# A change to a kernel

A Trainium2 kernel in Tile. Each change is traced through the code before it is run; then its result is given, and at the end why.

## The inputs

From the reference program:

~~~python
D_MODEL = 2048
BATCH = 1
SEQ = 512
DEPTH = 1
HEAD_DIM = 64
RWKV_WIDTH = 3 * D_MODEL // 8
POOL_WIDTH = D_MODEL // 4
SB_WIDTH = D_MODEL - RWKV_WIDTH - POOL_WIDTH
D_MIX = RWKV_WIDTH + POOL_WIDTH + SB_WIDTH
RWKV_HEADS = RWKV_WIDTH // HEAD_DIM
SB_HEADS = SB_WIDTH // HEAD_DIM
DECAY_RANK = 64
ICLR_RANK = 64
POOL_WINDOWS = (2, 4, 8, 16)
POOL_GROUPS = len(POOL_WINDOWS)
POOL_GROUP_WIDTH = POOL_WIDTH // POOL_GROUPS
SB_BLOCK = 128
RMS_EPS = 1e-6
GN_EPS = 64e-5
A_COLS = 4 * RWKV_WIDTH + DECAY_RANK + ICLR_RANK
B_COLS = 2 * POOL_WIDTH
C_COLS = 4 * SB_WIDTH
IN_COLS = A_COLS + B_COLS + C_COLS
kernel_name = "hymba_rwkv7_pool_stickbreak"
_first_inputs = setup_inputs
_narrow_inputs = setup_inputs
~~~

The reference program's inputs, by name, type and shape:

~~~text
x: float32 [1, 512, 2048]
norm_g: float32 [1, 2048]
w_in: float32 [1, 2048, 7296]
mu_a: float32 [1, 3200]
w_up: float32 [1, 64, 768]
w0: float32 [1, 768]
a_up: float32 [1, 64, 768]
a0: float32 [1, 768]
k_k: float32 [1, 768]
k_a: float32 [1, 768]
r_k: float32 [1, 12, 64]
gn_g: float32 [1, 768]
gn_b: float32 [1, 768]
pool_w: float32 [1, 4, 128, 128]
pool_scale: float32 [1, 512]
qn_g: float32 [1, 64]
kn_g: float32 [1, 64]
w_out: float32 [1, 2048, 2048]
~~~

## The kernel

This version passes the check below.

~~~python
import math
from contextlib import ExitStack
import concourse.bass as bass
import concourse.tile as tile
from concourse import mybir
from concourse._compat import with_exitstack
F32 = mybir.dt.float32
F32R = mybir.dt.float32r
AF = mybir.ActivationFunctionType
ALU = mybir.AluOpType
P = 128
D = 2048
T = 512
HD = 64
C = 64
NC_ = T // C
KT = D // P
NPAIR = 6
NPOOL = 4
WINDOWS = (2, 4, 8, 16)
RMS_EPS = 1e-6
GN_EPS = 64e-5
V_G = 0
V_MU = 16
V_W0 = 41
V_A0 = 47
V_KK = 53
V_KA = 59
V_RK = 65
V_GNG = 71
V_GNB = 77
V_PS = 83
V_QN = 87
V_KN = 88
NV = 89
K_ID = 0
K_ONE = 128
K_STRICT = 256
K_INCL = 320
K_ICNT = 384
K_UNIT = 448
NK = 449
NFIRST = 3
BANKS = {"pj": 2, "g": 3, "c": 2, "y": 1}
MARGIN = 1.5
TIGHT = 0.05
AHEAD = 300
EVACUATE = 25
DL = 4.0
def tile_order():
    tiles = [("wdad", 0)]
    for p in range(NPAIR):
        tiles += [("k", p), ("r", p), ("v", p), ("ga", p)]
        tiles += [("cq", p), ("ck", p), ("cv", p), ("cg", p)]
    for g in range(NPOOL):
        tiles += [("pu", g), ("pg", g)]
    return tiles
def tile_column(kind, i):
    rw, dec, pool = 768, 64, 512
    a_cols = 4 * rw + 2 * dec
    base = {
        "r": 0, "k": rw, "v": 2 * rw, "ga": 3 * rw, "wdad": 4 * rw,
        "pu": a_cols, "pg": a_cols + pool,
        "cq": a_cols + 2 * pool, "ck": a_cols + 2 * pool + rw,
        "cv": a_cols + 2 * pool + 2 * rw, "cg": a_cols + 2 * pool + 3 * rw,
    }[kind]
    return base + i * P
TILES = tile_order()
TILE_INDEX = {t: n for n, t in enumerate(TILES)}
MU_TILES = [t for t in TILES if t[0] in ("wdad", "k", "r", "v", "ga")]
MU_INDEX = {t: n for n, t in enumerate(MU_TILES)}
Y_TILE = {("a", i): i for i in range(6)} | {("b", i): 6 + i for i in range(4)} | {("c", i): 10 + i for i in range(6)}
class Pace:
    def __init__(self):
        self.now = 0.0
        self.ready = {}
        self.read = {}
        self.busy = {"dve": [], "act": [], "pool": []}
        self.slots = {}
        self.queue = 0.0
    @staticmethod
    def key(a):
        return a.tensor.name if hasattr(a, "tensor") else a.name
    @staticmethod
    def free(a):
        n = 1
        for e in a.shape[1:]:
            n *= e
        return n
    def place(self, eng, at, cost):
        q = self.busy[eng]
        i, t = 0, at
        for i, (b, e) in enumerate(q):
            if e <= t:
                continue
            if t + cost <= b:
                q.insert(i, (t, t + cost))
                break
            t = e
        else:
            q.append((t, t + cost))
        del q[:-80]
        return t + cost
    def cost(self, eng, f, out, ins):
        n = self.free(out)
        if eng == "act":
            return 0.2 + n * 0.00083
        if eng == "pool":
            if f in ("memset", "affine_select"):
                return 0.05 + n * 0.0011
            return 0.08 + n * (0.0028 if f == "tensor_scalar" else 0.0033)
        if f in ("tensor_scalar", "tensor_copy", "memset") and not any(self.key(a) in self.read_psum for a in ins):
            n *= 0.5
        return 0.065 + n * 0.00104
    read_psum = frozenset()
    def record(self, eng, f, out, ins):
        at = self.now
        for a in ins:
            at = max(at, self.ready.get(self.key(a), 0.0))
        end = self.place(eng, at, self.cost(eng, f, out, ins))
        self.ready[self.key(out)] = end + 0.12
        for a in ins:
            k = self.key(a)
            self.read[k] = max(self.read.get(k, 0.0), end)
    def matmul(self, out, lhsT, rhs):
        n = self.free(rhs)
        m = self.free(lhsT)
        if rhs.dtype == F32R:
            c = max(n / 2400.0, m * 0.00083)
        else:
            c = max(4 * max(n, 64) / 2400.0, 0.214 if m > 64 else 0.1) * (0.6 if m <= 64 or rhs.shape[0] <= 64 else 1.0)
        self.now += c + 0.004
        self.ready[self.key(out)] = self.now + 0.28
    def transfer(self, out, src):
        at = max(self.now, self.ready.get(self.key(src), 0.0))
        if at < self.now + 1.0:
            at = self.queue = max(at, self.queue) + 0.45
        self.ready[self.key(out)] = at + DL
    def bank(self, tag, bufs, nm):
        q = self.slots.setdefault(tag, [])
        if len(q) >= bufs:
            q.remove(min(q, key=lambda k: self.read.get(k, 1e9)))
        q.append(nm)
    def bank_at(self, tag, bufs):
        q = self.slots.get(tag, [])
        if len(q) < bufs:
            return 0.0
        return min(self.read.get(k, 1e9) for k in q)
class Timed:
    def __init__(self, engine, eng, pace):
        self.engine, self.eng, self.pace = engine, eng, pace
    def __getattr__(self, f):
        call = getattr(self.engine, f)
        if f == "preload_act_table_set":
            return call
        def issue(*args, **kw):
            aps = [a for a in list(args) + list(kw.values()) if hasattr(a, "shape")]
            out = kw["out"] if "out" in kw else args[0]
            ins = [a for a in aps if a is not out]
            if f != "memset":
                self.pace.record(self.eng, f, out, ins)
            return call(*args, **kw)
        return issue
@with_exitstack
def hybrid_trunk_kernel(ctx: ExitStack, tc: tile.TileContext, x, xT, w_in, w_out, vecs, consts, up_w, pool_w, out, tap=None):
    nc = tc.nc
    pace = Pace()
    pe = nc.tensor
    dve, act, pool = Timed(nc.vector, "dve", pace), Timed(nc.scalar, "act", pace), Timed(nc.gpsimd, "pool", pace)
    def dma(out, in_, queue=nc.sync):
        pace.transfer(out, in_)
        queue.dma_start(out=out, in_=in_)
    cp = ctx.enter_context(tc.tile_pool(name="cp", bufs=1))
    hp = ctx.enter_context(tc.tile_pool(name="hp", bufs=1))
    wp = ctx.enter_context(tc.tile_pool(name="wp", bufs=2))
    yp = ctx.enter_context(tc.tile_pool(name="yp", bufs=1))
    rp = ctx.enter_context(tc.tile_pool(name="rp", bufs=1))
    ap = ctx.enter_context(tc.tile_pool(name="ap", bufs=1))
    tp = ctx.enter_context(tc.tile_pool(name="tp", bufs=13))
    dr = ctx.enter_context(tc.tile_pool(name="dr", bufs=2, space=bass.MemoryType.DRAM))
    ps = ctx.enter_context(tc.tile_pool(name="ps", bufs=1, space=bass.MemoryType.PSUM))
    uid = [0]
    def name(s):
        uid[0] += 1
        return f"{s}_{uid[0]}"
    TW = T + 16
    def tmpr(s="tr"):
        return tp.tile([P, TW], F32R, tag="t", name=name(s))[:, 0:T]
    def tmp(s="t", cols=T):
        return tp.tile([P, TW], F32, tag="t", name=name(s))[:, 0:cols]
    def bank(tag, s):
        t = ps.tile([P, 512], F32, tag=tag, bufs=BANKS[tag], name=name(s))
        pace.bank(tag, BANKS[tag], Pace.key(t))
        return t
    def pj():
        return bank("pj", "pj")
    def gb(s="g"):
        return bank("g", s)
    def cb(s="c"):
        return bank("c", s)
    vec = cp.tile([P, NV], F32, name="vec")
    dma(out=vec, in_=vecs)
    kon = cp.tile([P, NK], F32, name="kon")
    ident = kon[:, K_ID:K_ID + P]
    bone = kon[:, K_ONE:K_ONE + P]
    strict = kon[:, K_STRICT:K_STRICT + C]
    incl = kon[:, K_INCL:K_INCL + C]
    unit = kon[:, K_UNIT:K_UNIT + 1]
    ones_c = cp.tile([P, P], F32, name="ones_c")
    dve.memset(ones_c, 1.0)
    bone_r = cp.tile([P, P], F32R, name="bone_r")
    bmean_r = cp.tile([P, P], F32R, name="bmean_r")
    biases = cp.tile([P, 4], F32, name="biases")
    for i, b in enumerate((RMS_EPS, GN_EPS, -0.5, 0.0)):
        dve.memset(biases[:, i:i + 1], b)
    eps_rms, eps_gn, neg_half = biases[:, 0:1], biases[:, 1:2], biases[:, 2:3]
    nvec = cp.tile([P, 14], F32, name="nvec")
    def load_constants():
        dma(out=kon, in_=consts)
        dve.tensor_copy(out=bone_r, in_=bone)
        dve.tensor_scalar(bmean_r, bone, 1.0 / HD, None, ALU.mult)
        dve.tensor_scalar(nvec[:, 0:12], vec[:, V_W0:V_W0 + 12], -1.0, None, ALU.mult)
        dve.tensor_scalar(nvec[:, 12:13], vec[:, V_QN:V_QN + 1], HD ** -0.5, None, ALU.mult)
    amr_flat = rp.tile([P, NC_ * 4 * C], F32, tag="amr", name="amr")
    amr = amr_flat.rearrange("p (c a t) -> p c a t", c=NC_, a=4)
    lt = rp.tile([P, NC_, 2, C], F32, tag="lt", name="lt")
    hh = [hp.tile([P, T], F32R, tag=f"hh{k}", name=f"hh{k}") for k in range(KT)]
    hl = [hp.tile([P, T], F32R, tag=f"hl{k}", name=f"hl{k}") for k in range(KT)]
    rstd = cp.tile([P, T], F32, name="rstd")
    xsum = cp.tile([P, 2, 4], F32, name="xsum")
    warm = ps.tile([P, 512], F32, tag="pj", bufs=BANKS["pj"], name="warm")
    for _ in range(11):
        pe.matmul(warm[:, 0:P], ones_c, ones_c, start=True, stop=True)
    xk = []
    raw0 = {}
    KQ = 4
    for pl, tag, parts in ((ap, "q2", 1), (ap, "k2", 1), (ap, "w30", 1), (rp, "bk", 2), (rp, "bkt", 2), (rp, "rx", 2),
                           (rp, "uv", 2), (None, "amr", 3), (ap, "w20", 1), (ap, "w21", 1)):
        if pl is None:
            xt = amr_flat[:, 0:parts * T].rearrange("p (k t) -> p k t", k=parts)
        else:
            xt = pl.tile([P, parts, T], F32, tag=tag, name=name("x"))
        k = len(xk)
        dma(out=xt, in_=xT[k:k + parts].rearrange("k p t -> p k t"))
        xk += [xt[:, i, :] for i in range(parts)]
        for n in range(NFIRST if len(xk) > 2 else 1):
            j = n if len(xk) > 2 else len(xk) - 1
            kq = 0 if len(xk) < 4 else (len(xk) - 1) // KQ
            if (kq, j) not in raw0:
                raw0[kq, j] = tmp("fr")
                dma(out=raw0[kq, j], in_=w_in[j, :, kq * KQ * P:(kq + 1) * KQ * P])
    def load_h(k):
        g = vec[:, V_G + k:V_G + k + 1]
        act.activation(hh[k], xk[k], AF.Copy, scale=g)
        dve.scalar_tensor_tensor(hl[k], xk[k], g, hh[k].bitcast(F32), ALU.mult, ALU.subtract)
    def row_sums():
        for i in range(8):
            xs = yp.tile([P, D // 2], F32, tag="y12" if i % 2 == 0 else "y14", name=name("xs"))
            dma(out=xs, in_=x[(i // 2) * P:(i // 2 + 1) * P, (i % 2) * (D // 2):(i % 2 + 1) * (D // 2)])
            act.activation(xs, xs, AF.Square, accum_out=xsum[:, i % 2, i // 2:i // 2 + 1])
    def newton_rsqrt(ms, eps, bias, t=None):
        y0 = tmp("y0")
        act.activation(y0, ms, AF.Ln, bias=bias)
        act.activation(y0, y0, AF.Exp, scale=-0.5)
        t = tmp("nt") if t is None else t
        dve.tensor_tensor(t, y0, y0, ALU.mult)
        dve.scalar_tensor_tensor(t, ms, eps, t, ALU.add, ALU.mult)
        dve.tensor_scalar(t, t, -0.5, 1.5, ALU.mult, ALU.add)
        return y0, t
    def emit_rstd():
        rt = cp.tile([P, 3, 4], F32, name="rt")
        ms, y0, t = rt[:, 0, :], rt[:, 1, :], rt[:, 2, :]
        dve.tensor_tensor(ms, xsum[:, 0, :], xsum[:, 1, :], ALU.add)
        dve.tensor_scalar(ms, ms, 1.0 / D, RMS_EPS, ALU.mult, ALU.add)
        act.activation(y0, ms, AF.Ln)
        act.activation(y0, y0, AF.Exp, scale=-0.5)
        dve.tensor_tensor(t, y0, y0, ALU.mult)
        dve.tensor_tensor(t, ms, t, ALU.mult)
        dve.tensor_scalar(t, t, -0.5, 1.5, ALU.mult, ALU.add)
        dve.tensor_tensor(y0, y0, t, ALU.mult)
        dg = tmp("dg")
        for i in range(4):
            dve.tensor_scalar(dg[:, i * P:(i + 1) * P], ident, y0[:, i:i + 1], None, ALU.mult)
        rb = gb("rb")
        pe.matmul(rb, ones_c, dg, start=True, stop=True)
        dve.tensor_copy(out=rstd, in_=rb)
    tasks = []
    def mm(o, lhsT, rhs, start=True, stop=True):
        pe.matmul(o, lhsT, rhs, start=start, stop=stop)
        pace.matmul(o, lhsT, rhs)
    def transpose(o, src):
        pe.transpose(o, src, ident)
        pace.now += 0.11
        pace.ready[Pace.key(o)] = pace.now + 0.28
    def need(*tiles, tag=None, margin=MARGIN):
        def at():
            t = max([pace.ready.get(Pace.key(a), 0.0) for a in tiles] + [0.0])
            return margin + (max(t, pace.bank_at(tag, BANKS[tag])) if tag else t)
        return at
    def soon(*tiles):
        return need(*tiles, margin=-1.5)
    def spawn(gen):
        tasks.append([gen, lambda: 0.0])
    def pump(force=False):
        for t in list(tasks):
            while t in tasks and (force or t[1]() <= pace.now):
                try:
                    t[1] = next(t[0])
                except StopIteration:
                    tasks.remove(t)
                    break
                if t[1] is None:
                    t[1] = lambda: 0.0
                    break
    got = {}
    def split(src):
        h = tmpr("sh")[:, 0:src.shape[-1]]
        l = tmpr("sl")[:, 0:src.shape[-1]]
        act.copy(out=h, in_=src)
        dve.tensor_tensor(l, src, h.bitcast(F32), ALU.subtract)
        return h, l
    def block_sum(o, blocks, parts):
        mm(o, blocks, parts[0], True, False)
        mm(o, blocks, parts[1], False, True)
    HK = KT // 2
    def split_weights(src):
        raw = wp.tile([P, HK * P], F32, tag="raw", bufs=2, name=name("raw"))
        dma(out=raw, in_=src)
        wh = wp.tile([P, HK * P], F32R, tag="wh", name=name("wh"))
        wl = wp.tile([P, HK * P], F32R, tag="wl", name=name("wl"))
        act.copy(out=wh, in_=raw)
        dve.tensor_tensor(wl, raw, wh.bitcast(F32), ALU.subtract)
        return wh, wl
    def three(out_ps, ah, al, bh, bl, first, last):
        mm(out_ps, ah, bh, first, False)
        pump()
        mm(out_ps, ah, bl, False, False)
        pump()
        mm(out_ps, al, bh, False, last)
        pump()
    stream = []
    for n in range(NFIRST, len(TILES)):
        for half in range(2):
            stream.append(w_in[n, :, half * HK * P:(half + 1) * HK * P])
    first_out = len(stream)
    for n in range(4):
        for kk in range(KT // 2):
            stream.append(w_out[n, kk])
    fetched = {}
    def fetch(i):
        if i < len(stream) and i not in fetched:
            with tc.high_priority(offset=AHEAD if i > 1 else 60):
                fetched[i] = split_weights(stream[i])
    def weights(i):
        fetch(i)
        fetch(i + 1)
        return fetched.pop(i)
    def project(n):
        o = pj()
        for half in range(2):
            wh, wl = weights(2 * (n - NFIRST) + half)
            for j in range(HK):
                k = half * HK + j
                sl = slice(j * P, (j + 1) * P)
                three(o, wh[:, sl], wl[:, sl], hh[k], hl[k], k == 0, k == KT - 1)
        return o
    def scaled(o):
        u = tmp("u")
        with tc.high_priority(offset=EVACUATE):
            dve.tensor_tensor(u, o, rstd, ALU.mult)
        return u
    def shifted(o, n, dst=None):
        mu = vec[:, V_MU + MU_INDEX[TILES[n]]:V_MU + MU_INDEX[TILES[n]] + 1]
        u = tmp("u", T + 1)
        pool.memset(u[:, 0:1], 0.0)
        with tc.high_priority(offset=EVACUATE):
            dve.tensor_tensor(u[:, 1:], o, rstd, ALU.mult)
        d = tmp("d")
        pool.tensor_tensor(d, u[:, :T], u[:, 1:], ALU.subtract)
        s = dst if dst is not None else d
        dve.scalar_tensor_tensor(s, d, mu, u[:, 1:], ALU.mult, ALU.add)
        return s
    def sigmoid(src, bias=None, post=None):
        e = tmp("e")
        if bias is None:
            act.activation(e, src, AF.Exp, scale=-1.0)
        else:
            act.activation(e, src, AF.Exp, scale=-1.0, bias=bias)
        pool.tensor_scalar(e, e, 1e18, None, ALU.min)
        act.activation(e, e, AF.Ln, bias=1.0)
        if post is None:
            act.activation(e, e, AF.Exp, scale=-1.0)
        else:
            act.activation(e, e, AF.Exp, scale=-1.0, bias=post)
        return e
    yt = {}
    ypair = {}
    def ytile(branch, i):
        n = Y_TILE[(branch, i)]
        if n >= 12:
            if n - n % 2 not in ypair:
                ypair[n - n % 2] = yp.tile([P, 2 * T], F32, tag=f"y{n - n % 2}", name=f"y{n - n % 2}")
            yt[n] = ypair[n - n % 2][:, n % 2 * T:(n % 2 + 1) * T]
            return yt[n]
        yt[n] = yp.tile([P, T], F32, tag=f"y{n}", name=f"y{n}")
        return yt[n]
    def scratch(slot, s):
        return yp.tile([P, T], F32, tag=f"y{6 + slot}", name=name(s))
    def silu_into(dst, src):
        s = sigmoid(src)
        pool.tensor_tensor(dst, src, s, ALU.mult)
    wd2 = cp.tile([P, T], F32R, name="wd2")
    ad2 = cp.tile([P, T], F32R, name="ad2")
    lo, hi = slice(0, HD), slice(HD, P)
    quad = ((0, lo, hi), (1, hi, lo))
    B = 32
    def rwkv(p):
        col = lambda v: vec[:, v + p:v + p + 1]
        while ("k", p) not in got or (p > 0 and not done.get(("mid", p - 1))):
            yield None
        ks = got.pop(("k", p))
        up = tmp("up", 2 * P)
        dma(out=up, in_=up_w[p])
        uph, upl = split(up)
        sq = tmp("sq")
        act.activation(sq, ks, AF.Square, scale=col(V_KK))
        sqp = split(sq)
        yield need(uph, upl, wd2, tag="g")
        dec = gb("dec")
        mm(dec, uph[:, 0:P], wd2, True, False)
        mm(dec, upl[:, 0:P], wd2, False, True)
        lam = sigmoid(dec, bias=nvec[:, p:p + 1], post=neg_half)
        yield need(ad2, tag="g")
        av = gb("av")
        mm(av, uph[:, P:2 * P], ad2, True, False)
        mm(av, upl[:, P:2 * P], ad2, False, True)
        a = sigmoid(av, bias=nvec[:, 6 + p:7 + p])
        yield need(*sqp, tag="g")
        ss = gb("ss")
        block_sum(ss, bone_r, sqp)
        rn = sq
        dve.tensor_scalar(rn, ss, 1e-24, None, ALU.max)
        act.activation(rn, rn, AF.Ln)
        act.activation(rn, rn, AF.Exp, scale=-0.5)
        c = tmp("c")
        for j in range(NC_):
            cj = slice(j * C, (j + 1) * C)
            dve.tensor_tensor_scan(c[:, cj], unit.to_broadcast([P, C]), lam[:, cj], 0.0, ALU.mult, ALU.add)
        e = tmp("E", NC_ * (C + 1)).rearrange("p (c t) -> p c t", c=NC_)
        pool.memset(e[:, :, 0:1], 1.0)
        c3 = c.rearrange("p (c t) -> p c t", t=C)
        act.activation(e[:, :, 1:], c3, AF.Exp, scale=-1.0)
        ei = lam
        act.activation(ei, c, AF.Exp)
        ei3 = ei.rearrange("p (c t) -> p c t", t=C)
        ec = rp.tile([P, NC_], F32, tag="ec", name=name("ec"))
        pool.tensor_copy(out=ec, in_=e[:, :, C])
        yield soon(rn)
        kkn = rn
        dve.scalar_tensor_tensor(kkn, ks, col(V_KK), rn, ALU.mult, ALU.mult)
        kk3 = kkn.rearrange("p (c t) -> p c t", t=C)
        ba = c
        dve.tensor_tensor(ba, kkn, a, ALU.mult)
        ba3 = ba.rearrange("p (c t) -> p c t", t=C)
        kp = a
        dve.tensor_scalar(a, a, 1.0, col(V_KA), ALU.subtract, ALU.mult)
        dve.scalar_tensor_tensor(kp, a, 1.0, ks, ALU.add, ALU.mult)
        kp3 = kp.rearrange("p (c t) -> p c t", t=C)
        while p > 0 and not done.get(("rwkv", p - 1)):
            yield None
        bk = rp.tile([P, NC_, 2, C], F32, tag="bk", name=name("bk"))
        for h, s, other in quad:
            pool.memset(amr[other, :, h, :], 0.0)
            dve.scalar_tensor_tensor(bk[s, :, h, :], ba3[s], -1.0, ei3[s], ALU.mult, ALU.mult)
            dve.tensor_tensor(bk[s, :, 1 - h, :], kp3[s], ei3[s], ALU.mult)
            dve.tensor_tensor(amr[s, :, h, :], kk3[s], e[s, :, 0:C], ALU.mult)
        while ("r", p) not in got:
            yield None
        rs = got.pop(("r", p))
        r3 = rs.rearrange("p (c t) -> p c t", t=C)
        dve.tensor_tensor(amr[lo, :, 2, :], r3[lo], e[lo, :, 1:], ALU.mult)
        pool.tensor_tensor(amr[hi, :, 3, :], r3[hi], e[hi, :, 1:], ALU.mult)
        m1 = tmp("m1")
        dve.scalar_tensor_tensor(m1, rs, col(V_RK), kp, ALU.mult, ALU.mult)
        yield soon(rs)
        bkt = rp.tile([P, NC_, P], F32, tag="bkt", name=name("bkt"))
        rx = rp.tile([P, NC_, 2, C], F32, tag="rx", name=name("rx"))
        ms = strict.rearrange("p (o t) -> p o t", o=1)
        mi = incl.rearrange("p (o t) -> p o t", o=1)
        for half in range(2):
            cs = slice(4 * half, 4 * half + 4)
            for h, s, other in quad:
                yield need(*([amr_flat, bk] if half == 0 and h == 0 else []), tag="g")
                g = gb("gm")
                for j in range(4):
                    cc = 4 * half + j
                    mm(g[:, j * P:(j + 1) * P], bk[:, cc, :, :], amr[:, cc, h:4:2, :])
                g4 = g.rearrange("p (c a t) -> p c a t", c=4, a=2)
                dve.tensor_tensor(lt[s, cs, h, :], g4[s, :, 0, :], ms[s].to_broadcast([HD, 4, C]), ALU.mult)
                dve.tensor_tensor(amr[other, cs, h, :], g4[other, :, 0, :], ms[other].to_broadcast([HD, 4, C]), ALU.mult)
                dve.tensor_tensor(rx[:, cs, h, :], g4[:, :, 1, :], mi.to_broadcast([P, 4, C]), ALU.mult)
        s1 = dr.tile([32, B, B], F32, tag="s1", name=name("s1"))
        s2 = dr.tile([32, B, B], F32, tag="s2", name=name("s2"))
        s1v = s1.rearrange("(c h b) s t -> s c h b t", h=2, b=2)
        s2v = s2.rearrange("(c h b) s t -> s c h b t", h=2, b=2)
        for h in range(2):
            for b in range(2):
                r0 = h * HD + b * B
                dma(out=s1v[:, :, h, b, :], in_=lt[r0:r0 + B, :, h, b * B:(b + 1) * B])
        for half in range(2):
            yield need(bk, tag="g")
            tr = gb("tr")
            for j in range(4):
                transpose(tr[:, j * P:(j + 1) * P], bk[:, 4 * half + j, :, :])
            act.copy(out=bkt[:, 4 * half:4 * half + 4, :], in_=tr.rearrange("p (c t) -> p c t", c=4))
        nblk = rp.tile([P, B, B], F32, tag="bk", name=name("nblk"))
        xblk = tmp("xblk", 8 * B).rearrange("p (i t) -> p i t", t=B)
        s1r = s1.rearrange("k (i g) t -> g k i t", g=4)
        s2r = s2.rearrange("k (i g) t -> g k i t", g=4)
        for r in range(4):
            dma(out=nblk[r * B:(r + 1) * B], in_=s1)
        dma(out=xblk, in_=s1r)
        yield soon(xblk)
        pr = tmp("pr")
        for j in range(1, B - 1):
            m = B - 1 - j
            ni = (j + 3) // 4
            prv = pr[:, :ni * m].rearrange("p (s t) -> p s t", t=m)
            dve.tensor_tensor(prv, xblk[:, 0:ni, j:j + 1].to_broadcast([P, ni, m]),
                              nblk[:, j:j + 1, j + 1:B].to_broadcast([P, ni, m]), ALU.mult)
            dve.tensor_tensor(xblk[:, 0:ni, j + 1:B], xblk[:, 0:ni, j + 1:B], prv, ALU.add)
            if j % 6 == 0:
                yield soon(xblk)
        for r in range(4):
            dve.memset(xblk.rearrange("p i t -> p (i t)")[r * B:(r + 1) * B, r:8 * B:B + 4], 1.0)
        dma(out=s2r, in_=xblk)
        for h in range(2):
            for b in range(2):
                r0 = h * HD + b * B
                dma(out=lt[r0:r0 + B, :, h, b * B:(b + 1) * B], in_=s2v[:, :, h, b, :])
        while ("v", p) not in got:
            yield None
        vs = got.pop(("v", p))
        m1p = split(m1)
        yield need(*m1p, tag="g")
        bn = gb("bn")
        block_sum(bn, bone_r, m1p)
        bv = scratch(0, "bv")
        dve.tensor_tensor(bv, bn, vs, ALU.mult)
        uv = rp.tile([P, NC_, 2, C], F32, tag="uv", name=name("uv"))
        yield need(vs, tag="g")
        vt = gb("vt")
        for j in range(4):
            transpose(vt[:, j * P:(j + 1) * P], vs[:, j * P:(j + 1) * P])
        vt4 = vt.rearrange("p (c h v) -> p c h v", c=4, h=2)
        for h, dst in ((0, hi), (1, lo)):
            for par, src in ((0, lo), (1, hi)):
                dve.tensor_copy(out=uv[dst, par::2, h, :], in_=vt4[src, :, h, :])
        yield soon(lt)
        xt = tmp("xt", NC_ * B)
        xt3 = xt.rearrange("p (c t) -> p c t", t=B)
        for h in range(2):
            dve.transpose(xt3[h * HD:h * HD + B], lt[h * HD:h * HD + B, :, h, 0:B])
        yield need(xt, tag="g")
        q1 = gb("q1")
        w1 = tmp("w1", NC_ * B)
        for cc in range(NC_):
            for h in range(2):
                r0 = h * HD
                mm(q1[r0 + B:r0 + 2 * B, cc * B:(cc + 1) * B], lt[r0:r0 + B, cc, h, B:C], xt3[r0:r0 + B, cc, :])
        for h in range(2):
            r0 = h * HD + B
            dve.tensor_copy(out=w1[r0:r0 + B, :], in_=q1[r0:r0 + B, :NC_ * B])
        yield need(w1, tag="g")
        q2 = gb("q2")
        for cc in range(NC_):
            for h in range(2):
                r0 = h * HD
                mm(q2[r0:r0 + B, cc * B:(cc + 1) * B], w1[r0 + B:r0 + C, cc * B:(cc + 1) * B], lt[r0 + B:r0 + C, cc, h, B:C])
        for h in range(2):
            r0 = h * HD
            dve.tensor_copy(out=lt[r0:r0 + B, :, h, B:C], in_=q2[r0:r0 + B, :NC_ * B].rearrange("p (c t) -> p c t", t=B))
        done[("mid", p)] = True
        y = scratch(1, "yc")
        for h, s, o in quad:
            pool.memset(uv[s, 0, h, :], 0.0)
        for cc in range(NC_):
            last = cc + 1 == NC_
            yield need(amr_flat, uv, tag="c", margin=TIGHT)
            wus = cb("wus")
            wps, ups, sps = wus[:, 0:P], wus[:, P:P + C], wus[:, 2 * P:3 * P]
            mm(wps, amr[:, cc, 0:2, :], uv[:, cc, :, :])
            wsb = rp.tile([P, C], F32, tag="wsb", bufs=2, name=name("wsb"))
            dve.tensor_copy(out=wsb[lo, :], in_=wps[lo, 0:C])
            dve.tensor_copy(out=wsb[hi, :], in_=wps[hi, C:P])
            if not last:
                se = rp.tile([P, C], F32, tag="se", bufs=2, name=name("se"))
                for h, s, o in quad:
                    pool.tensor_scalar(se[s, :], uv[s, cc, h, :], ec[s, cc:cc + 1], None, ALU.mult)
            yield need(wsb, lt, tag="y" if cc % 4 == 0 else None, margin=TIGHT)
            mm(ups, lt[:, cc, :, :], wsb)
            if cc % 4 == 0:
                ybank = bank("y", "y")
            yps = ybank[:, (cc % 4) * P:(cc % 4 + 1) * P]
            mm(yps, uv[:, cc, :, :], amr[:, cc, 2:4, :], True, False)
            dve.tensor_copy(out=uv[lo, cc, 0, :], in_=ups[lo, :])
            dve.tensor_copy(out=uv[hi, cc, 1, :], in_=ups[hi, :])
            yield need(uv, margin=TIGHT + 0.1)
            if not last:
                mm(sps, bkt[:, cc, :], uv[:, cc, :, :])
                for h, s, o in quad:
                    dve.scalar_tensor_tensor(uv[s, cc + 1, h, :], sps[s, h * C:(h + 1) * C], ec[s, cc:cc + 1], se[s, :], ALU.mult, ALU.add)
            mm(yps, uv[:, cc, :, :], rx[:, cc, :, :], False, True)
            if cc % 4 == 3:
                y4 = ybank.rearrange("p (c h t) -> p c h t", c=4, h=2)
                yo = y[:, (cc - 3) * C:(cc + 1) * C].rearrange("p (c t) -> p c t", t=C)
                for h, s, o in quad:
                    act.copy(out=yo[s], in_=y4[s, :, h, :])
        done[("rwkv", p)] = True
        yp2 = split(y)
        yield need(*yp2, tag="g")
        mu = gb("mu")
        block_sum(mu, bmean_r, yp2)
        dve.tensor_tensor(y, y, mu, ALU.subtract)
        sq = tmp("sq")
        act.activation(sq, y, AF.Square)
        sqp = split(sq)
        yield need(*sqp, tag="g")
        var = gb("var")
        block_sum(var, bmean_r, sqp)
        act.activation(sq, var, AF.Ln, bias=eps_gn)
        act.activation(sq, sq, AF.Exp, scale=-0.5)
        dve.scalar_tensor_tensor(y, y, col(V_GNG), sq, ALU.mult, ALU.mult)
        dve.scalar_tensor_tensor(y, y, col(V_GNB), bv, ALU.add, ALU.add)
        gate = yt[Y_TILE[("a", p)]]
        dve.tensor_tensor(gate, y, gate, ALU.mult)
        done[("gn", p)] = True
    def attention(p):
        qk = []
        for kind, gain, slot in (("cq", nvec[:, 12:13], 2), ("ck", vec[:, V_KN:V_KN + 1], 3)):
            while (kind, p) not in got:
                yield None
            raw = got.pop((kind, p))
            dst = scratch(slot, kind)
            sq = tmp("qs")
            act.activation(sq, raw, AF.Square)
            sqp = split(sq)
            yield need(*sqp, tag="g")
            ms = gb("qm")
            block_sum(ms, bmean_r, sqp)
            y0, t = newton_rsqrt(ms, RMS_EPS, eps_rms, sq)
            dve.scalar_tensor_tensor(raw, raw, gain, y0, ALU.mult, ALU.mult)
            dve.tensor_tensor(dst, raw, t, ALU.mult)
            qk.append(dst)
        q, k = qk
        yield need(q, k)
        kr = tmpr("kr")
        act.copy(out=kr, in_=k)
        klo = tmpr("klo")
        dve.tensor_tensor(klo, k, kr.bitcast(F32), ALU.subtract)
        head = []
        for h in range(2):
            s = slice(h * HD, (h + 1) * HD)
            other = hi if h == 0 else lo
            q2 = ap.tile([P, T], F32R, tag="q2", name=name("q2"))
            k2 = ap.tile([P, T], F32R, tag="k2", name=name("k2"))
            act.copy(out=q2[s, :], in_=q[s, :])
            dve.tensor_tensor(q2[other, :], q[s, :], q2[s, :].bitcast(F32), ALU.subtract)
            dve.tensor_copy(out=k2[s, :], in_=kr[s, :])
            act.copy(out=k2[other, :], in_=k[s, :])
            kl2 = ap.tile([P, T], F32R, tag="kl2", name=name("kl2"))
            pool.tensor_copy(out=kl2[s, :], in_=klo[s, :])
            pool.tensor_copy(out=kl2[other, :], in_=klo[s, :])
            blocks = {}
            for segs, width in ((((3, 0),), 512), (((2, 0), (0, 384)), 512), (((1, 0),), 256)):
                yield need(q2, k2, kl2, tag="g")
                z = gb("z")
                for i, off in segs:
                    mm(z[:, off:off + (i + 1) * P], q2[:, i * P:(i + 1) * P], k2[:, 0:(i + 1) * P], True, False)
                    mm(z[:, off:off + (i + 1) * P], q2[:, i * P:(i + 1) * P], kl2[:, 0:(i + 1) * P], False, True)
                zz = z[:, 0:width]
                n = ap.tile([P, 512], F32, tag="n", bufs=2, name=name("n"))
                n = n[:, 0:width]
                act.activation(n, zz, AF.Abs)
                act.activation(n, n, AF.Exp, scale=-1.0)
                act.activation(n, n, AF.Ln, bias=1.0)
                dve.scalar_tensor_tensor(n, zz, 0.0, n, ALU.max, ALU.add)
                d0 = segs[0][0] * P
                nd = len(segs)
                pat = [[0, nd], [-1, P]] if nd > 1 else [[-1, P]]
                diag = lambda t: t[:, d0:d0 + nd * P].rearrange("p (a t) -> p a t", a=nd) if nd > 1 else t[:, d0:d0 + P]
                pool.affine_select(out=diag(n), in_=diag(n), pattern=pat, compare_op=ALU.is_gt, fill=0.0, base=0, channel_multiplier=1)
                w = ap.tile([P, width], F32, tag=f"w{segs[0][0]}{h}", name=name("w"))
                for i, off in segs:
                    sg = slice(off, off + (i + 1) * P)
                    dve.tensor_tensor_scan(w[:, sg][:, ::-1], unit.to_broadcast([P, (i + 1) * P]), n[:, sg][:, ::-1], 0.0, ALU.mult, ALU.add)
                dve.tensor_tensor(w, zz, w, ALU.subtract)
                pool.affine_select(out=diag(w), in_=diag(w), pattern=pat, compare_op=ALU.is_gt, fill=-1e5, base=0, channel_multiplier=1)
                act.activation(w, w, AF.Exp)
                for i, off in segs:
                    for j in range(i + 1):
                        blocks[(i, j)] = w[:, off + j * P:off + (j + 1) * P]
            head.append(blocks)
            if h == 0:
                while ("cv", p) not in got:
                    yield None
                vs = got.pop(("cv", p))
                yield need(vs, tag="g", margin=MARGIN + 2.0)
                vt = ap.tile([P, 4, P], F32, tag="vt", name=name("vt"))
                vps = gb("vps")
                for j in range(4):
                    transpose(vps[:, j * P:(j + 1) * P], vs[:, j * P:(j + 1) * P])
                act.copy(out=vt, in_=vps.rearrange("p (j c) -> p j c", j=4))
        o = None
        for js, width in (((0,), 512), ((1, 3), 512), ((2,), 256)):
            parts = []
            for h in range(2):
                yield need(*head[h].values(), tag="g", margin=MARGIN + 2.0)
                tps = gb("wT")
                pos = {}
                off = 0
                for j in js:
                    pos[j] = slice(off, off + T - j * P)
                    for i in range(j, 4):
                        transpose(tps[:, off:off + P], head[h][(i, j)])
                        off += P
                home = {(0, 0): "q2", (0, 1): "k2", (1, 0): "kl2", (2, 0): "q2", (2, 1): "k2"}.get((js[0], h))
                wt = ap.tile([P, T], F32, tag=home, name=name("wt"))[:, 0:width] if home else tmp("wt", width)
                (dve.tensor_copy if h == 0 else act.copy)(out=wt, in_=tps[:, 0:width])
                parts.append(wt)
            yield need(*parts, vt, tag="g" if o is None else None)
            if o is None:
                o = gb("o")
            for j in js:
                for h, s in ((0, lo), (1, hi)):
                    mm(o[s, j * P:T], vt[:, j, s], parts[h][:, pos[j]], j == 0, j == 2)
        while ("cg", p) not in got:
            yield None
        y = yt[Y_TILE[("c", p)]]
        dve.tensor_tensor(y, o, y, ALU.mult)
        done[("att", p)] = True
    def pooling(g):
        while ("pu", g) not in got:
            yield None
        u = got.pop(("pu", g))
        win = WINDOWS[g]
        pw = tmp("pw", P)
        dma(out=pw, in_=pool_w[g])
        cur = u
        span = 1
        while span < win:
            nxt = tmp("psum", 16 + T)
            pool.memset(nxt[:, 0:16], 0.0)
            dve.tensor_tensor(nxt[:, 16:], cur[:, 16:], cur[:, 16 - span:16 + T - span], ALU.add)
            cur = nxt
            span *= 2
        d = tmp("pd")
        dve.scalar_tensor_tensor(d, cur[:, 16:], 1.0 / win, u[:, 16:], ALU.mult, ALU.subtract)
        edge = tp.tile([P, 16], F32, tag="edge", bufs=1, name=name("edge"))
        dve.tensor_tensor(edge[:, 0:win], cur[:, 16:16 + win], kon[:, K_ICNT + g * 16:K_ICNT + g * 16 + win], ALU.mult)
        dve.tensor_tensor(d[:, 0:win], edge[:, 0:win], u[:, 16:16 + win], ALU.subtract)
        while ("pg", g) not in got or not done.get(("gn", NPAIR - 1)) or not done.get(("att", NPAIR - 1)):
            yield None
        yield need(d, pw, tag="g")
        o = gb("po")
        mm(o, pw, d)
        y = ytile("b", g)
        dve.scalar_tensor_tensor(y, o, vec[:, V_PS + g:V_PS + g + 1], got.pop(("pg", g)), ALU.mult, ALU.mult)
        done[("pool", g)] = True
    done = {}
    act.preload_act_table_set("natural_log_exp_and_others")
    def finish(n, o):
        kind, i = TILES[n]
        if kind == "wdad":
            wa = shifted(o, n)
            th = act.activation(wa[lo, :], wa[lo, :], AF.Tanh)
            with tc.issue_after(th.ins):
                act.preload_act_table_set("natural_log_exp_and_others")
            act.copy(out=wd2[lo, :], in_=wa[lo, :])
            dve.tensor_tensor(wd2[hi, :], wa[lo, :], wd2[lo, :].bitcast(F32), ALU.subtract)
            act.copy(out=ad2[hi, :], in_=wa[hi, :])
            dve.tensor_tensor(ad2[lo, :], wa[hi, :], ad2[hi, :].bitcast(F32), ALU.subtract)
        elif kind in ("k", "r", "v"):
            got[(kind, i)] = shifted(o, n)
        elif kind == "ga":
            silu_into(ytile("a", i), shifted(o, n))
        elif kind in ("cq", "ck", "cv"):
            got[(kind, i)] = scaled(o)
        elif kind == "cg":
            silu_into(ytile("c", i), scaled(o))
            got[(kind, i)] = True
        elif kind == "pu":
            u = tmp("pu", 16 + T)
            pool.memset(u[:, 0:16], 0.0)
            dve.tensor_tensor(u[:, 16:], o, rstd, ALU.mult)
            got[(kind, i)] = u
        else:
            u = scaled(o)
            silu_into(u, u)
            got[(kind, i)] = u
    first = [bank(("c", "c", "y")[n], "first") for n in range(NFIRST)]
    for kq in range(KT // KQ):
        parts = []
        for j in range(KQ):
            load_h(kq * KQ + j)
            if j < NFIRST:
                raw = raw0[kq, j]
                fh, fl = (yp.tile([P, T], F32R, tag=f"y{6 * (kq % 2) + 2 * j + i}", name=name("first")) for i in range(2))
                act.copy(out=fh, in_=raw)
                dve.tensor_tensor(fl, raw, fh.bitcast(F32), ALU.subtract)
                parts.append((fh, fl))
        for j in range(KQ):
            k = kq * KQ + j
            for n in range(NFIRST):
                sl = slice(j * P, (j + 1) * P)
                three(first[n], parts[n][0][:, sl], parts[n][1][:, sl], hh[k], hl[k], k == 0, k == KT - 1)
    load_constants()
    with tc.high_priority(offset=100):
        row_sums()
    for h, s, other in quad:
        pool.memset(amr[other, :, 2 + h, :], 0.0)
        pool.memset(lt[s, :, 1 - h, :], 0.0)
    def begin():
        yield need(xsum, tag="g")
        emit_rstd()
        for n in range(NFIRST):
            finish(n, first[n])
    spawn(begin())
    for p in range(NPAIR):
        spawn(rwkv(p))
        spawn(attention(p))
    for g in range(NPOOL):
        spawn(pooling(g))
    for n in range(NFIRST, len(TILES)):
        finish(n, project(n))
    order = list(range(6)) + list(range(10, 16)) + list(range(6, 10))
    while len(tasks) > 1:
        pump(True)
    yh, yl = {}, {}
    def split_y(i):
        k = order[i]
        while 6 <= k < 10 and tasks:
            pump(True)
        yh[k] = hp.tile([P, T], F32R, tag=f"hh{i}", name=f"yh{k}")
        yl[k] = hp.tile([P, T], F32R, tag=f"hl{i}", name=f"yl{k}")
        act.copy(out=yh[k], in_=yt[k])
        dve.tensor_tensor(yl[k], yt[k], yh[k].bitcast(F32), ALU.subtract)
    tags = ("c", "c", "y") + ("g",) * 3 + ("pj",) * 2
    used = 0
    for nb in range(4):
        accs = []
        for tb in range(4):
            accs.append(bank(tags[used % 8], "oacc"))
            used += 1
        for i2 in range(KT // 2):
            if nb == 0:
                split_y(2 * i2)
                split_y(2 * i2 + 1)
            wh, wl = weights(first_out + nb * (KT // 2) + i2)
            for tb in range(4):
                ts_ = slice(tb * P, (tb + 1) * P)
                for i in (2 * i2, 2 * i2 + 1):
                    k = order[i]
                    sl = slice((i % 2) * 512, (i % 2) * 512 + 512)
                    three(accs[tb], yh[k][:, ts_], yl[k][:, ts_], wh[:, sl], wl[:, sl], i == 0, i == KT - 1)
        for tb in range(4):
            xr = tmp("xr")
            dma(out=xr, in_=x[tb * P:(tb + 1) * P, nb * 512:(nb + 1) * 512])
            dve.tensor_tensor(xr, accs[tb], xr, ALU.add)
            dma(out=out[tb * P:(tb + 1) * P, nb * 512:(nb + 1) * 512], in_=xr)
    if tap is not None:
        for i in range(KT):
            dma(out=tap[i], in_=yt[i])
def _pack(inputs):
    import numpy as np
    f = {n: np.asarray(a) for n, a in inputs.items()}
    x = np.ascontiguousarray(f["x"][0])
    xT = np.ascontiguousarray(x.T).reshape(KT, P, T)
    w = f["w_in"][0]
    w_in = np.empty((len(TILES), P, KT, P), w.dtype)
    for n, (kind, i) in enumerate(TILES):
        c0 = tile_column(kind, i)
        w_in[n] = w[:, c0:c0 + P].reshape(KT, P, P).transpose(1, 0, 2)
    w_in = w_in.reshape(len(TILES), P, KT * P)
    order = list(range(6)) + list(range(10, 16)) + list(range(6, 10))
    wo = f["w_out"][0].reshape(KT, P, 4, 512)[order]
    w_out = np.ascontiguousarray(wo.reshape(KT // 2, 2, P, 4, 512).transpose(3, 0, 2, 1, 4)).reshape(4, KT // 2, P, 1024)
    vecs = np.zeros((P, NV), x.dtype)
    def put(at, v):
        v = np.asarray(v).reshape(-1, P)
        vecs[:, at:at + v.shape[0]] = v.T
    put(V_G, f["norm_g"][0])
    for n, (kind, i) in enumerate(MU_TILES):
        c0 = tile_column(kind, i)
        put(V_MU + n, f["mu_a"][0][c0:c0 + P])
    put(V_W0, f["w0"][0])
    put(V_A0, f["a0"][0])
    put(V_KK, f["k_k"][0])
    put(V_KA, f["k_a"][0])
    put(V_RK, f["r_k"][0])
    put(V_GNG, f["gn_g"][0])
    put(V_GNB, f["gn_b"][0])
    put(V_PS, f["pool_scale"][0])
    put(V_QN, np.tile(f["qn_g"][0], 2))
    put(V_KN, np.tile(f["kn_g"][0], 2))
    consts = np.zeros((P, NK), np.float32)
    i = np.arange(P)
    consts[:, K_ID:K_ID + P] = np.eye(P)
    consts[:, K_ONE:K_ONE + P] = (i[:, None] // HD) == (i[None, :] // HD)
    t = np.arange(C)
    consts[:, K_STRICT:K_STRICT + C] = (i[:, None] % C) < t[None, :]
    consts[:, K_INCL:K_INCL + C] = (i[:, None] % C) <= t[None, :]
    for g, win in enumerate(WINDOWS):
        consts[:, K_ICNT + 16 * g:K_ICNT + 16 * g + 16] = 1.0 / np.minimum(np.arange(1, 17), win)
    consts[:, K_UNIT] = 1.0
    ups = np.stack([np.tile(f[n][0], (2, 1)).reshape(P, NPAIR, P) for n in ("w_up", "a_up")], axis=2)
    up_w = ups.transpose(1, 0, 2, 3).reshape(NPAIR, P, 2 * P)
    return {
        "x": x, "xT": xT, "w_in": w_in, "w_out": w_out, "vecs": vecs, "consts": consts,
        "up_w": np.ascontiguousarray(up_w), "pool_w": np.ascontiguousarray(f["pool_w"][0]),
    }
def kernel(**inputs):
    import numpy as np
    import concourse.bacc as bacc
    from concourse.bass_utils import run_bass_kernel_spmd
    arrays = _pack(inputs)
    nc = bacc.Bacc("TRN2", target_bir_lowering=False, num_devices=1)
    args = {}
    for n, a in arrays.items():
        args[n] = nc.dram_tensor(f"in_{n}", a.shape, mybir.dt.from_np(a.dtype), kind="ExternalInput").ap()
    out = nc.dram_tensor("out_0", (T, D), F32, kind="ExternalOutput").ap()
    with tile.TileContext(nc) as tc:
        hybrid_trunk_kernel(tc, *args.values(), out)
    r = run_bass_kernel_spmd(nc, [{f"in_{n}": a for n, a in arrays.items()}], core_ids=[0])
    return np.asarray(r.results[0]["out_0"]).reshape(1, T, D)
~~~

## The check

Each version is built for the chip and then run in the instruction-level simulator with its race detector on. The run must end, and the outputs must be finite and agree with the reference within bounds. A version can fail by a data race, a semaphore race, a deadlock, NaN or inf, wrong values, a read of memory that it has not written, or a refusal by the build. The simulator fills memory that was never written with NaN and refuses most reads of bytes that still belong to an earlier tile. Tile gives a tile its slot at its first write; tiles of one tag take their slots in the order in which the code first writes them, while other ready work may be reordered; a deadlock over slots is found when the kernel is built. The race detector takes semaphore waits and drains, with what follows from them, as order. Queue order serves between TensorE's matmuls and transposes, except in the row-tile case below; on another engine it does not order a compute instruction's write after an earlier compute instruction's read, whatever the distance. It also counts as data races, when nothing orders them, two engines on one PSUM bank and 32-partition quadrant, reads included; two matmuls from different row tiles of one tiling mode into one bank and quadrant; and two Pool instructions in which different Q7 cores both read or both write the same 16 partitions, the cores being counted from each operand's start partition. A wait on an engine's compute instruction covers its earlier compute instructions. Most reads of SBUF or PSUM bytes last written under another tensor's name are refused, padding included.

## Change 1, to the kernel above

~~~diff
--- before.py
+++ after.py
@@ -107,11 +107,13 @@
             return 0.2 + n * 0.00083
         if eng == "pool":
             if f in ("memset", "affine_select"):
-                return 0.05 + n * 0.0011
-            return 0.08 + n * (0.0028 if f == "tensor_scalar" else 0.0033)
-        if f in ("tensor_scalar", "tensor_copy", "memset") and not any(self.key(a) in self.read_psum for a in ins):
+                return 0.2 + n * 0.0015
+            return 0.1 + n * 0.0031
+        if f == "tensor_tensor_scan":
+            n *= 2
+        if f in ("tensor_scalar", "memset"):
             n *= 0.5
-        return 0.065 + n * 0.00104
+        return 0.165 + n * 0.00104
     read_psum = frozenset()
     def record(self, eng, f, out, ins):
         at = self.now
@@ -126,7 +128,7 @@
         n = self.free(rhs)
         m = self.free(lhsT)
         if rhs.dtype == F32R:
-            c = max(n / 2400.0, m * 0.00083)
+            c = max(n / 2400.0 + 0.010, 0.19 * m / 128)
         else:
             c = max(4 * max(n, 64) / 2400.0, 0.214 if m > 64 else 0.1) * (0.6 if m <= 64 or rhs.shape[0] <= 64 else 1.0)
         self.now += c + 0.004
~~~

### Trace

1. The diff, hunk by hunk.
   - `Pace.cost`, Pool branch: memset and affine_select go from `0.05 + n * 0.0011` to `0.2 + n * 0.0015`; other Pool operations become `0.1 + n * 0.0031`.
   - `Pace.cost`, Vector branch: `tensor_tensor_scan` doubles `n`; `tensor_copy` loses its halving; the `read_psum` test goes; the fixed term rises from 0.065 to 0.165.
   - `Pace.matmul`, F32R branch: `max(n / 2400.0 + 0.010, 0.19 * m / 128)`.
   - No tile, tag, bank, shape or index is named. Only the Python estimates of time change.

2. Is every new expression valid Python on its inputs? `n` comes from `free(out)`, an int, and `n *= 2` is fine. `f` is the method name string. `self.read_psum` is still a class attribute, now unread. `m` is `free(lhsT)`: 128 gives 0.19, and n = 512 gives 0.2133 + 0.010 = 0.2233, against 0.2133 before. Nothing raises.

3. Where do the estimates reach the instructions? `pump` tests `t[1]() <= pace.now`, and `need` returns `margin + max(t, pace.bank_at(...))`. So the estimates choose the matmul after which a generator resumes, and so the program order of traced instructions. Semaphores come from Tile, which derives dependences from that order. The question is whether any order reachable by `pump` is illegal.

4. Values between generators: are they guarded by flags or by time? `rwkv` waits with `while ("k", p) not in got`, `while ("r", p) not in got`, `done.get(("mid", p - 1))` and `done.get(("rwkv", p - 1))`. `amr`, `lt`, `bk` and `uv` are rewritten only after `("rwkv", p - 1)`. These are flags, unaffected by cost.

5. Unflagged values: `wd2` and `ad2` are written in `finish(0, ...)`, inside `begin`, after `emit_rstd()`. `begin` is spawned first, but can `rwkv(0)` pass it? It needs `("k", 0)` in `got`, which `finish(1, ...)` sets, also in `begin`, after `finish(0)`. Closed by `TILES` order: wdad, k, r.
   `rstd` is read by `finish(3, ...)` in the main loop, after `project(3)`. Does `begin` run by then? It yields `need(xsum, tag="g")`. `pace.ready` for xsum is set by the `row_sums` records. Main time across one projection is 48 matmuls. Each is now max(0.0633, 0.19) + 0.004 when n = 512: 0.2233 + 0.004 = 0.227, so about 10.9 us, against 10.4 before. Those projections have `rhs = hh[k]`, n = 512.

6. Would xsum be ready within that? `row_sums` starts at `now` after 144 matmuls of about 0.227, near 32.7 us. Its eight transfers chain through `queue`, each 0.45 apart, `DL` 4.0: if `queue` lies behind `now`, the last is ready near 32.7 + 3.6 + 4.0 = 40.3. The Square costs 0.2 + 1024 × 0.00083 = 1.05; eight on Scalar take 8.4 at most if serial, from about 37.2 to 45.6.
   Margin 1.5 and 0.12 would then put `begin` near 47, later than 32.7 + 10.9 = 43.6, which would read `rstd` unwritten. But `record` raises `at` only from `ins`, and `ins` excludes `out` by identity. In `act.activation(xs, xs, AF.Square, accum_out=...)` `out` is the first positional `xs`; the second is the same object, so `a is not out` drops it. The remaining input is the accumulator slice. So the Square is not held by the transfer.

7. Step 6 corrected: the record's `out` is `xs`, so `ready[xs]` is set and `ready` for xsum is not. No other line sets it before `begin`. `need(xsum, tag="g")` thus yields 1.5 + max(0, `bank_at("g")`), and with no g bank yet taken `bank_at` gives 0. The result is 1.5, far below `now` of 32.7. `begin` runs at the first two pumps of `project(3)`, whatever the costs. That closes the `rstd` question.

8. Slot order: tag `t` has 13 slots, and generators hold temporaries across yields. A resume at a different matmul changes how allocations interleave. Could a cycle arise, such as a held temporary whose last reader is traced after a fourteenth allocation that it needs? In `rwkv`, `e`, `m1`, `kp`, `rs` and `vs` live long; `attention` holds `raw`, `kr`, `klo`; `shifted` adds two per tile. Also `got` holds k, r, v, cq, ck, cv tiles until consumed. This count depends on when tasks resume, so it is the exposed place. Higher Vector and Pool costs push resumes later by roughly 0.1 us per operation, and the xblk loop's 30 steps add about 6 us. Each rwkv iteration has 8 projections, near 87 us, so the slack is sizeable.

9. PSUM: `g` has three banks, `c` two, `y` one. `o` in attention is held from `gb("o")` until `cg` arrives, while others use two banks. `cg` is main-loop work on `pj`, so no task is needed for it. `vps`, `tps` and `z` are each read before the next yield. `wus` in `c` is held over two yields by one rwkv at a time. `first` on `c`, `c`, `y` is read in `begin`, before `rwkv` reaches `cb`. A later resume adds no holder there.

10. `ytile` and `scratch` share `y6` to `y9`: `scratch` uses slots 0–3, and `pooling` waits on `("gn", 5)` and `("att", 5)`. Flags again. The pairs `y12` and `y14` used by `xs` are freed by their Squares, traced before any `ytile("c", 2)`.

11. Weighing. No data, operand or semaphore rule changes; the edit retunes a scheduler whose every trace order gets its semaphores from Tile. The one remaining risk is a slot cycle in tag `t`, whose exact interleaving cannot be fully replayed by hand. The riskiest shift, `begin` before `finish(3)`, is closed by `need(xsum, tag="g")` evaluating to 1.5. A pass is forecast, with deadlock over `t` slots as the alternative.

Verdict before the run: it passes the check (chance of passing: 77 in 100).

### Result

The version deadlocked.

~~~text
DeadlockException: Deadlock detected!
Tile yh10_8031 (needed by I-8033, InstTensorCopy from kernel.py::164) is waiting for a slot of tag 'hh6' of pool 'hp' (bufs=1); all of that tag's slots are held by hh6_102.
Tile yh0_7917 (needed by I-7919, InstTensorCopy from kernel.py::164) is waiting for a slot of tag 'hh0' of pool 'hp' (bufs=1); all of that tag's slots are held by hh0_96.
Tile yh11_8035 (needed by I-8037, InstTensorCopy from kernel.py::164) is waiting for a slot of tag 'hh7' of pool 'hp' (bufs=1); all of that tag's slots are held by hh7_103.
Tile yh12_8069 (needed by I-8071, InstTensorCopy from kernel.py::164) is waiting for a slot of tag 'hh8' of pool 'hp' (bufs=1); all of that tag's slots are held by hh8_104.
Tile yh1_7921 (needed by I-7923, InstTensorCopy from kernel.py::164) is waiting for a slot of tag 'hh1' of pool 'hp' (bufs=1); all of that tag's slots are held by hh1_97.
Tile yh13_8073 (needed by I-8075, InstTensorCopy from kernel.py::164) is waiting for a slot of tag 'hh9' of pool 'hp' (bufs=1); all of that tag's slots are held by hh9_105.
Tile yh2_7955 (needed by I-7957, InstTensorCopy from kernel.py::164) is waiting for a slot of tag 'hh2' of pool 'hp' (bufs=1); all of that tag's slots are held by hh2_98.
Tile yh14_8107 (needed by I-8109, InstTensorCopy from kernel.py::164) is waiting for a slot of tag 'hh10' of pool 'hp' (bufs=1); all of that tag's slots are held by hh10_106.
Tile psum_1161_7002 (needed by I-7003, InstMemset from kernel.py::164) is waiting for a slot of tag 't' of pool 'tp' (bufs=13); all of that tag's slots are held by d_753_4623, d_896_5435, d_914_5577, d_927_5670, m1_1111_6706, pd_1070_6462, pd_1130_6780, pu_1155_6989, pw_1068_6457, pw_1127_6772, pw_1160_7000, u_1088_6593, u_1142_6882.
Tile pj_1179_7177 (needed by I-7184, InstMatmult from kernel.py::291) is waiting for a slot of tag 'pj' of pool 'ps' (bufs=2); all of that tag's slots are held by pj_1156_6992, pj_1171_7089.
[cut]
~~~

## Trying a fix

Step 8 saw the exposed tag, but trusted the slack. The printed `t` entry has `psum_1161` waiting in `pooling(2)`. Eight of its 13 holders belong to pooling: `pd_1070`, `pw_1068`, `u_1088`; `pd_1130`, `pw_1127`, `u_1142`; `pu_1155`, `pw_1160`. The first two groups wait for `("gn", 5)` and `("att", 5)`. By name counts the other five are likely `m1_1111` and v of pair 4 (`d_753`), then k, r, v of pair 5. `rwkv(4)` must still allocate the two tiles of `split(m1)`, behind `psum_1161`, so nothing drains. The `hh` and `pj` lines follow; the message is cut. Dearer Vector records, likely mainly `0.165`, made `rwkv` resume later. A repair can finish the flagged work before pool tiles take slots; later pooling allocations would leave eight `pu`/`pg` tiles.

~~~diff
--- before.py
+++ after.py
@@ -835,4 +835,6 @@
         spawn(pooling(g))
     for n in range(NFIRST, len(TILES)):
+        while TILES[n][0] == "pu" and not (done.get(("gn", NPAIR - 1)) and done.get(("att", NPAIR - 1))):
+            pump(True)
         finish(n, project(n))
     order = list(range(6)) + list(range(10, 16)) + list(range(6, 10))
~~~

Every pair tile is projected before the first `pu`, so the loop ends, and each pooling generator then finds both flags set. A forced `pump` runs one generator up to a flag, so temporaries overlap less. The risk is `rwkv(4)` starting under the new loop: six waiting k, r, v tiles and six temporaries make 12 of 13, leaving one for `attention(5)`. An earlier hidden overlap in another tag is the lesser risk. A pass is likelier. Chance of passing: 77 in 100.

The patched version passed the check.

The run confirms that finishing `("gn", 5)` and `("att", 5)` before the first `pu` projection removes the deadlock; it does not prove which estimate delayed `rwkv`, and the patched version was not run on a chip. The patch cures the fault and keeps the new estimates. In the traced order it gives up interleaving the pool projections with leftover pair work. Finishing the flagged work first is one repair, not the only possible one: it is enough that the slots left free cover what the setters still allocate. No similar guard bounds the lag of `rwkv` behind earlier pairs' projections.

## Why change 1 failed

By the stated check, tiles of one tag are first written in code order, so the tiles held across a flag must leave enough slots of tag `t` for every tile of that tag that is first written before the flag's setter is done. Here the held tiles took all 13. Before the change nothing in the code enforced this: the old estimates likely resumed the RWKV work early enough. The patched version puts the setters' remaining allocations ahead of the pool tiles.

On a chip. The build stops while the instructions are being ordered, so no program exists and nothing reaches a chip.

The trace in hindsight. Step 8 found the right place, "tag `t` has 13 slots", and the right mechanism, but closed it with "the slack is sizeable". It never summed the holders, and its list omitted `pooling`, whose `d`, `pw` and `pg` tile are three slots per group kept across the spin.

Step 10 quoted the decisive condition, "`pooling` waits on `("gn", 5)` and `("att", 5)`", and took it only as protection for `y6` to `y9`. It did not ask what is held meanwhile.

Step 8's figures are also loose. A 512-wide `tensor_copy` rises from about 0.33 to 0.70, not by 0.1, and a 512-wide Pool `tensor_tensor` falls from about 1.77 to 1.69.

Two smaller slips change no conclusion. Step 5's `max(0.0633, 0.19)` is the value for n = 128; for n = 512 it is `max(0.2233, 0.19)`, which its 0.227 uses. Step 7's "first two pumps" is one: `pump` keeps calling `next` while the yielded time is not after `pace.now`, so `begin` finishes in the first.

Step 4 is correct that flags guard values, but they do not guard slots. The wait in `pooling` is the same in all three versions; the patch makes sure that the flags are set before the pool tiles take slots.

To carry over. When a change retunes estimates that decide the order in which generators are traced, count for each shared tag the tiles held across flag waits, both by parked generators and by values that wait to be consumed, as in `got`. Then check that the slots left suffice for every tile of that tag first written until the flag is set.
